# A change to a kernel

A Trainium2 kernel in Tile. Each change is traced through the code before it is run; then its result is given, and at the end why.

## The inputs

From the reference program:

~~~python
D_MODEL = 1024
BATCH = 1
SEQ = 256
DEPTH = 2
N_EVEN = (DEPTH + 1) // 2
N_ODD = DEPTH // 2
EPS = 1e-6
GDN_HEADS = D_MODEL // 256
GDN_DK = 128
GDN_DV = 128
GDN_CONV = 4
GDN_CHUNK = 64
SB_HEADS = D_MODEL // 128
SB_DH = 64
SB_BLOCK = 128
RET_HEADS = D_MODEL // 256
RET_DK = 256
RET_DV = 512
RET_CHUNK = 128
ROPE_BASE = 10000.0
FFN_HIDDEN = ((8 * D_MODEL // 3 + 255) // 256) * 256
GDN_QK = GDN_HEADS * GDN_DK
GDN_VW = GDN_HEADS * GDN_DV
SB_W = SB_HEADS * SB_DH
HYB_SPLITS = (GDN_QK, GDN_QK, GDN_VW, GDN_VW, GDN_HEADS, GDN_HEADS, SB_W, SB_W, SB_W)
HYB_IN = sum(HYB_SPLITS)
CONV_CH = 2 * GDN_QK + GDN_VW
MIX_W = GDN_VW + SB_W
RET_QK = RET_HEADS * RET_DK
RET_VW = RET_HEADS * RET_DV
RET_SPLITS = (RET_QK, RET_QK, RET_VW, RET_VW)
RET_IN = sum(RET_SPLITS)
MIX_WIDTH = D_MODEL
LRU_WIDTH = MIX_WIDTH // 2
LRU_BLOCKS = 8
LRU_BLOCK_DIM = LRU_WIDTH // LRU_BLOCKS
CONV_WIDTH = 4
LRU_C = 8.0
N_HEADS = 8
HEAD_DIM = (MIX_WIDTH - LRU_WIDTH) // N_HEADS
def setup_inputs(seed=0):
    out = dict(first_inputs(seed))
    for name, value in second_inputs(seed + 1).items():
        if name != "x":
            out[name + "_2"] = value
    return out
def setup_inputs(seed=0):
    import zlib
    import numpy as np
    out = dict(_drawn_inputs(seed))
    spreads = {}
    factors = {'sb_q_norm': 4.908,
     'sb_k_norm': 5.047,
     'lru_ba_2': 24.877,
     'lru_bx_2': 8.0,
     'cmp_pos_k_2': 33.556,
     'cmpk_b1_2': 50.342,
     'cmpk_b2_2': 64.0,
     'cmp_pos_v_2': 4.536,
     'cmpv_b1_2': 6.725,
     'cmpv_b2_2': 4.46,
     'gn_lru_g_2': 5.456,
     'gn_nsa_g_2': 5.116}
    for name, (base, spread) in spreads.items():
        noise = np.random.default_rng([zlib.crc32(name.encode()), seed]).standard_normal(out[name].shape)
        drawn = base * np.exp(spread * noise) if base else spread * noise
        out[name] = __import__('jax').numpy.asarray(drawn.astype(out[name].dtype))
    for name, factor in factors.items():
        out[name] = (out[name] * factor).astype(out[name].dtype)
    return out
~~~

## The kernel

This version passes the check below. Parts that the changes do not touch are left out, as marked.

~~~python
import numpy as np
import contextlib
import concourse.bass as bass
import concourse.tile as tile
from concourse import mybir
D, T, HID, NE = 1024, 256, 2816, 22
PAR = []
for _l in range(2):
    PAR += [(f"ada_b{_l}", 48), (f"nm{_l}", 8), (f"nf{_l}", 8)]
PAR += [("hconv", 48), ("sbq", 1), ("sbk", 1)]
for _l in range(2):
    PAR += [(f"bin{_l}", 16), (f"cw{_l}", 16), (f"cb{_l}", 4), (f"ba{_l}", 4), (f"bx{_l}", 4),
# ... lines 13 to 41 left out
def constants():
# ... lines 43 to 56 left out
    G = {}
# ... lines 58 to 70 left out
    R = {}
# ... lines 72 to 85 left out
    N = {}
# ... lines 87 to 102 left out
def _const_arrays():
    arrs, at = {}, {}
# ... lines 105 to 110 left out
        at[name] = o
    return arrs, at
def pack(I):
    I = {k: np.asarray(v) for k, v in I.items()}
    A, _ = _const_arrays()
# ... lines 116 to 124 left out
    order = []
# ... lines 126 to 138 left out
    fm, tm, gt, wo, bd, cw1 = [], [], [], [], [], []
# ... lines 140 to 148 left out
    for l in range(2):
# ... lines 150 to 178 left out
        par[f"posk{l}"] = np.concatenate([I["cmp_pos_k_2"][l].T] * 2)
        par[f"posv{l}"] = np.concatenate([I["cmp_pos_v_2"][l].T] * 2)
# ... lines 181 to 187 left out
    A["sec_fm"], A["sec_tm"], A["sec_g"] = np.stack(fm), np.stack(tm), np.stack(gt)
    A["sec_out"], A["sec_bd"], A["cmp_w1"] = np.stack(wo), np.stack(bd), np.stack(cw1)
    A["par"] = np.concatenate([par[n] for n, _ in PAR], axis=1)
    A["row"] = np.concatenate([row[n] for n, _ in ROW])[None]
    A["lnrow"] = np.stack([np.stack([I[n][l] for n in ("ln1_g_2", "ln1_b_2", "ln2_g_2", "ln2_b_2")]) for l in range(2)])
# ... lines 193 to 199 stand in the diff
U32 = mybir.dt.uint32
BF16 = mybir.dt.bfloat16
F16 = mybir.dt.float16
AF = mybir.ActivationFunctionType
ALU = mybir.AluOpType
PSUM = bass.MemoryType.PSUM
# ... lines 206 to 211 stand in the diff
        for o in others:
            next(o, None)
    for o in others:
        for _ in o:
            pass
def twice(steps):
    for _ in steps:
        next(steps, None)
        yield
class Body:
    def __init__(self, tc, I, out, stages=ALL_STAGES):
        self.tc, self.nc, self.I, self.out, self.stages = tc, tc.nc, I, out, stages
        self.at = _const_arrays()[1]
# ... lines 225 to 230 left out
    def con(self, name, t=None, table="k_base"):
        o, w = self.at[table][name]
        return (self.BASE if t is None else t)[:, o:o + w]
    def load_const(self, pool, table, after=None):
# ... lines 235 to 238 left out
    def load(self, t, a, after=None):
        if after is None:
            self.nc.scalar.dma_start(t, a)
        else:
            with self.tc.issue_after(after.ins):
# ... lines 244 to 251 stand in the diff
        hi = self.HL.tile([128, 1024], F32R, name="whi", tag="whi")
        lo = self.HL.tile([128, 1024], F32R, name="wlo", tag="wlo")
        with self.behind("act"):
            self.last_hi = self.nc.scalar.activation(hi[:, :n], src, AF.Copy)
        with self.behind("dve"):
            self.last_split = self.nc.vector.tensor_sub(lo[:, :n], src, hi[:, :n].bitcast(F32))
        return hi, lo
    def behind(self, engine):
        n, ins = self.fence[engine]
        self.fence[engine] = (n - 1, ins)
        return self.tc.issue_after(ins) if 0 <= n < self.FENCED else contextlib.nullcontext()
    def units(self, ap, n):
        for i in range(0, n, 2):
            t = self.load2(ap[i:i + 2])
            for j in range(2):
                yield self.split(t[:, j, :])
    def fm_product(self, out, unit):
        nc = self.nc
        whi, wlo = unit
        for k in range(8):
            a, b = whi[:, k * 128:(k + 1) * 128], wlo[:, k * 128:(k + 1) * 128]
            nc.tensor.matmul(out, a, self.hhi[:, k, :], start=(k == 0), stop=False)
            nc.tensor.matmul(out, a, self.hlo[:, k, :], start=False, stop=False)
            nc.tensor.matmul(out, b, self.hhi[:, k, :], start=False, stop=(k == 7))
    def tm_product(self, outs, unit, j, kc, cols, nunits):
        nc = self.nc
        whi, wlo = unit
# ... lines 279 to 288 left out
    def narrow(self, W, w, n):
        nc = self.nc
        hi = W.tile([128, 8 * n], F32R, name="nhi", bufs=1)
        lo = W.tile([128, 8 * n], F32R, name="nlo", bufs=1)
# ... lines 293 to 304 left out
        for ti in range(2):
            nc.tensor.transpose(out[:, ti, :], t[:, ti * 128:(ti + 1) * 128], self.ident[0:n, 0:n])
        yield out
    def out_product(self, outs, unit, ahi, alo, first, last, tis=(0, 1), halves=(0, 1)):
        nc = self.nc
        whi, wlo = unit
        for ti in tis:
            xh, xl = ahi[:, ti * 128:(ti + 1) * 128], alo[:, ti * 128:(ti + 1) * 128]
            for half in halves:
                s = slice(half * 512, half * 512 + 512)
                nc.tensor.matmul(outs[ti][half], xh, whi[:, s], start=first, stop=False)
                nc.tensor.matmul(outs[ti][half], xh, wlo[:, s], start=False, stop=False)
            for half in halves:
                s = slice(half * 512, half * 512 + 512)
                nc.tensor.matmul(outs[ti][half], xl, whi[:, s], start=False, stop=last)
    def out_tail(self, acc, tail):
        for ti in range(2):
            for half in range(2):
                for i, (unit, ahi, alo) in enumerate(tail):
                    self.out_product(acc, unit, ahi, alo, False, i == len(tail) - 1, tis=(ti,), halves=(half,))
    def acc4(self):
        return [[self.ps([128, 512], "a") for _ in range(2)] for _ in range(2)]
    def rsqrt(self, pool, src, n, scale, eps, name):
        nc = self.nc
        r = pool.tile([128, n], F32, name=name)
        nc.vector.tensor_scalar(r, src, scale, eps, op0=ALU.mult, op1=ALU.add)
        nc.gpsimd.tensor_tensor(r, r, self.con("mhalf")[:, 0:1].to_broadcast([128, n]), op=ALU.pow)
        return r
    def rsqrt2(self, pool, halves, eps, name):
        nc = self.nc
        r = pool.tile([128, 1], F32, name=name)
# ... lines 336 to 342 stand in the diff
            if k % 8 == 0:
                p4 = {i: self.ps([128, 2, 2, 128]) for i in range(k, min(k + 8, nk), 2)}
                for ti in range(2):
                    for i, p in p4.items():
                        for q in range(2):
                            if diag is None:
                                nc.tensor.transpose(p[:, q, ti, :], src(ti, i + q), self.ident)
                            else:
                                nc.tensor.matmul(p[:, q, ti, :], src(ti, i + q), diag[ti], start=True, stop=True)
            pv = p4[k].rearrange("p a b c -> p a (b c)")
            d = slice(first + k, first + k + 2)
            if scale is None:
# ... lines 355 to 361 stand in the diff
                                               scale=scale[:, c:c + 1])
                dve = nc.vector.tensor_copy(hi[:, d, :], f)
                nc.vector.tensor_sub(lo[:, d, :], f, hi[:, d, :].bitcast(F32))
# ... lines 365 to 382 stand in the diff
        self.rms = []
        for ti in range(2):
            ss = P.tile([128, 2], F32, name="nss", tag="nss")
            for half in range(2):
                s = slice(half * 512, half * 512 + 512)
                x = self.X[:, ti, s]
                t = P.tile([128, 512], F32, name="gres", tag="gres")
                if acc is not None:
                    nc.vector.tensor_mul(t, acc[ti][half], gt[:, s])
                    nc.vector.tensor_add(x, x, t)
                if norm:
                    nc.scalar.activation(t, x, AF.Square, scale=1.0 / 32, accum_out=ss[:, half:half + 1])
# ... lines 395 to 399 left out
    def mod_norm(self, gain, sc, sh):
# ... lines 401 to 407 left out
        self.to_fm(lambda ti, k: self.X[:, ti, k * 128:(k + 1) * 128], 8, self.hhi, self.hlo, scale=g, bias=sh,
                   diag=self.rms)
        self.rms = []
    def ada_steps(self, l, groups, paired=False, pool=None):
        nc = self.nc
        mod = self.mod.setdefault(l, {})
        for i in groups:
            mod[i] = self.MOD.tile([128, 8], F32, name=f"mod{l}_{i}")
        order = [(i, c) for c in range(0, 8, 2) for i in groups] if paired else [(i, c) for i in groups for c in range(0, 8, 2)]
        for i, c in order:
            m, j = mod[i], i * 8 + c
            t2 = self.load2(self.I["ada"][l, j:j + 2]) if pool is None else None
            for q in range(2):
# ... lines 421 to 425 left out
                nc.vector.scalar_tensor_tensor(t, t, 1.0, self.crow, op0=ALU.mult, op1=ALU.mult,
                                               accum_out=m[:, c + q:c + q + 1])
# ... lines 428 to 431 left out
        t = self.GT.tile([128, 1024], F32, name="gt", tag="gt")
        for half in range(2):
# ... lines 434 to 440 left out
    def out_all(self, acc, ap, hi, lo, n, first=0):
        U = {}
        order = [(first + i) % n for i in range(n)]
# ... lines 444 to 452 left out
        self.out_tail(acc, [(U[c], hi[c], lo[c]) for c in order[-2:]])
    def hyb(self):
        nc, tc, I = self.nc, self.tc, self.I
        m = self.mod[0]
        self.mod_norm(self.par("nm0"), m[1], m[0])
        with tc.tile_pool(name="hy", bufs=1) as P, tc.tile_pool(name="hw", bufs=2) as W:
# ... lines 459 to 471 left out
            def conv(p, ch, dst):
# ... lines 473 to 476 left out
                acc = W.tile([128, 256], F32, name="cacc")
# ... lines 478 to 483 left out
            def squares(ss, src, cols, n):
                s = W.tile([128, 256], F32, name="sqr")
                nc.scalar.activation(s, src, AF.Square)
                def sums():
# ... lines 488 to 519 left out
            def others():
# ... lines 521 to 583 left out
            gt = self.gate_row(0, 2)
            self.new_m()
            mhi, mlo = self.mhi, self.mlo
            self.gdn_out(P, O[0], norms[0], vb0[0], sg, mhi, mlo)
            acc = self.acc4()
            hi = [mhi[:, c, :] for c in range(4)] + [shi[:, c, :] for c in range(4)]
            lo = [mlo[:, c, :] for c in range(4)] + [slo[:, c, :] for c in range(4)]
# ... lines 591 to 598 left out
        nc.scalar.activation(ax, ax, AF.Exp, scale=-1.0)
# ... lines 600 to 605 left out
        nc.scalar.activation(ax, ax, AF.Ln, bias=self.con("one"))
# ... lines 607 to 632 left out
        tri, ident = self.con("tri"), self.ident
# ... lines 634 to 641 left out
        D, LT, AT, X, XT, vb = [], [], [], [], [], []
# ... lines 643 to 746 left out
        pv = self.ps([128, 4, 128], "a")
# ... lines 748 to 834 left out
        nc, I = self.nc, self.I
        m = self.mod[l]
        self.mod_norm(self.par(f"nf{l}"), m[4], m[3])
        with self.tc.tile_pool(name="ff", bufs=2) as W:
# ... lines 839 to 842 left out
    def ffn_loop(self, l, extra, W):
        nc, I = self.nc, self.I
        gt = None
        acc = self.acc4()
        raw_out, prev = None, None
        tail = []
        for j in range(23):
            if j < 22:
# ... lines 851 to 856 left out
                a = W.tile([128, 256], F32, name="fa")
                nc.scalar.activation(a, p[:, 0, :], AF.Silu)
                nc.vector.tensor_mul(a, a, p[:, 1, :])
                ahi = W.tile([128, 256], F32R, name="fah", bufs=3)
                alo = W.tile([128, 256], F32R, name="fal", bufs=3)
# ... lines 862 to 864 left out
            if prev is not None:
                i, ro, ahi, alo = prev
# ... lines 867 to 873 left out
        for _ in extra:
            pass
        gt = self.gate_row(l, 5)
        self.out_tail(acc, tail)
        self.x_norm(acc, gt, norm=(l == 0))
    def ret(self, ada=()):
        nc, tc, I = self.nc, self.tc, self.I
        m = self.mod[1]
        self.mod_norm(self.par("nm1"), m[1], m[0])
        with tc.tile_pool(name="re", bufs=1) as P, tc.tile_pool(name="rw", bufs=2) as W:
# ... lines 884 to 916 left out
            for h in range(4):
# ... lines 918 to 920 left out
                v = W.tile([128, 2, 512], F32, name="rv")
# ... lines 922 to 930 left out
                for ti in range(2):
                    next(extra, None)
                    d = W.tile([128, 512], F32, name="rdump", tag="rsil")
                    nc.vector.scalar_tensor_tensor(d, o[:, ti, h, :], 1.0, o[:, ti, h, :], op0=ALU.mult, op1=ALU.mult,
                                                   accum_out=ss[:, ti, h:h + 1])
# ... lines 936 to 950 left out
            gt = self.gate_row(1, 2)
            acc = self.acc4()
            self.out_all(acc, I["ret_out"], [ohi[:, c, :] for c in range(16)], [olo[:, c, :] for c in range(16)], 16)
            self.x_norm(acc, gt)
    def mix(self, l):
        nc, tc, I = self.nc, self.tc, self.I
        self.x_to_h()
        par = lambda n: self.par(f"{n}{l}")
        with tc.tile_pool(name="mx", bufs=1) as P, tc.tile_pool(name="mw", bufs=2) as W:
# ... lines 960 to 962 left out
            bias = par("bin")
# ... lines 964 to 969 left out
            gw = P.tile([128, 192], F32, name="sgw")
# ... lines 971 to 1023 left out
            for part in (0, 1):
# ... lines 1025 to 1035 left out
                acc = [[self.ps([128, 512]) for _ in range(2)] for _ in range(2)]
                c0 = 4 * part
                self.out_all(acc, I["sec_out"][l, c0:c0 + 4], [yhi[:, c0 + c, :] for c in range(4)],
                             [ylo[:, c0 + c, :] for c in range(4)], 4)
                for ti in range(2):
                    for half in range(2):
                        s = slice(half * 512, half * 512 + 512)
                        rc = r[:, ti:ti + 1]
                        if part == 0:
                            nc.vector.tensor_scalar(z[:, ti, s], self.X[:, ti, s], ALPHA, None, op0=ALU.mult)
                            nc.vector.scalar_tensor_tensor(z[:, ti, s], acc[ti][half], rc, z[:, ti, s],
                                                           op0=ALU.mult, op1=ALU.add)
                        else:
                            nc.vector.scalar_tensor_tensor(z[:, ti, s], acc[ti][half], rc, z[:, ti, s],
                                                           op0=ALU.mult, op1=ALU.add,
                                                           accum_out=zs[:, ti, half:half + 1])
                            self.layer_norm(z, zs, l, 0, ti, half)
# ... lines 1053 to 1059 stand in the diff
        stats = self.ln_stats(z, zs, ti, half, zn)
        if half == 0:
            return
        mean, r = stats
        nc.vector.tensor_scalar(zn[:, ti, :], z[:, ti, :], mean, None, op0=ALU.add)
        d = P.tile([128, 128], F32, name="nrd", tag=f"nrd{ti}", bufs=1)
        nc.vector.tensor_scalar(d, self.ident, r[:, 0:1], None, op0=ALU.mult)
        diag.append(d)
        rs.append(r)
    def ln_stats(self, z, zs, ti, half, dump):
        nc, P = self.nc, self.WK
        s = slice(half * 512, half * 512 + 512)
# ... lines 1072 to 1076 left out
        nc.scalar.activation(dump[:, ti, s], z[:, ti, s], AF.Square, bias=m[:, 0:1], scale=1.0 / 32,
                             accum_out=var[:, half:half + 1])
        if half == 0:
            return
        nc.vector.tensor_scalar(m[:, 1:2], zs[:, ti, 0:1], zs[:, ti, 1:2], -1.0 / 1024, op0=ALU.add, op1=ALU.mult)
        nc.vector.tensor_sub(m[:, 2:3], zs[:, ti, 0:1], zs[:, ti, 1:2])
        nc.vector.tensor_scalar(m[:, 2:3], m[:, 2:3], m[:, 2:3], -1.0 / 1048576, op0=ALU.mult, op1=ALU.mult)
        r = P.tile([128, 1], F32, name="lnr", tag="lnr")
        nc.vector.tensor_scalar(m[:, 2:3], m[:, 2:3], 1e-5, None, op0=ALU.add)
        nc.vector.tensor_scalar(r, var[:, 0:1], var[:, 1:2], m[:, 2:3], op0=ALU.add, op1=ALU.add)
# ... lines 1087 to 1093 stand in the diff
        return G
    def finish(self, z, zs, l, which, ti, half):
        nc = self.nc
        if ti == half == 0:
            self.last_rows, self.stats = self.ln_rows(l, which), []
        stats = self.ln_stats(z, zs, ti, half, self.X)
        if half == 1:
            self.stats.append(stats)
# ... lines 1102 to 1108 stand in the diff
                nc.vector.scalar_tensor_tensor(y[:, ti, s], z[:, ti, s], mean, G[:, 0, s], op0=ALU.add, op1=ALU.mult)
        for ti, (mean, r) in enumerate(self.stats):
            for s in halves:
                nc.vector.scalar_tensor_tensor(y[:, ti, s], y[:, ti, s], r, G[:, 1, s], op0=ALU.mult, op1=ALU.add)
                nc.sync.dma_start(self.out[0, ti * 128:ti * 128 + 128, s], y[:, ti, s])
    def settle(self):
        if self.pending is None:
            return
        nc = self.nc
        z, rs = self.pending[0], self.pending[4]
        l, which = self.pend_rows
        G = self.ln_rows(l, which)
        with self.tc.issue_after(self.last_split.ins):
            for ti in range(2):
                nc.vector.scalar_tensor_tensor(self.X[:, ti, :], z[:, ti, :], rs[ti], G[:, 0, :], op0=ALU.mult, op1=ALU.mult)
                nc.vector.tensor_add(self.X[:, ti, :], self.X[:, ti, :], G[:, 1, :])
        self.pending = None
# ... lines 1126 to 1173 left out
        nc.scalar.activation(ab, ab, AF.Exp, scale=-1.0)
        nc.scalar.activation(ab, ab, AF.Ln, bias=self.con("one"))
# ... lines 1176 to 1215 left out
        nc.scalar.activation(th, th, AF.Sqrt, scale=0.25)
# ... lines 1217 to 1233 left out
    def nsa(self, P, W, q, kbd, vs, kcb, vcb, gts, distr, slope, yf):
# ... lines 1235 to 1252 left out
        for ti in range(2):
# ... lines 1254 to 1256 left out
        def weights(c, ti):
            nk, d0 = 128 * (ti + 1), 128 * ti
# ... lines 1259 to 1262 left out
            for b in range(2):
# ... lines 1264 to 1267 left out
                for g in range(2):
                    nc.scalar.activation(s[:, g, b, 0:nk], p[:, g, 0:nk], AF.Exp, bias=mx[:, b, g:g + 1],
                                         accum_out=sm[:, g, b:b + 1])
# ... lines 1271 to 1298 left out
        for c in range(4):
            for ti in range(2):
                cur = weights(c, ti)
                if c == 0 and ti == 0:
                    for half in range(2):
                        pt = self.ps([64, 4, 128], "a")
                        for i in range(4):
                            j = 4 * half + i
                            nc.tensor.transpose(pt[:, i, :], sc[:, 2 * j:2 * j + 2, :].rearrange("p a b -> p (a b)"), self.ident)
                        nc.scalar.activation(cT[:, 4 * half:4 * half + 4, :], pt, AF.Copy)
                if prev is not None:
                    values(*prev)
                if ti == 0:
                    po = self.ps([128, 256], "a")
                prev = (c, ti, po, cur)
                yield
        values(*prev)
# ... lines 1316 to 1351 stand in the diff
                    with tc.issue_after(self.last_hi.ins):
# ... lines 1353 to 1400 stand in the diff
                        s = slice(half * 512, half * 512 + 512)
                        nc.vector.scalar_tensor_tensor(z[:, ti, s], self.X[:, ti, s], ALPHA, acc[ti][half],
                                                       op0=ALU.mult, op1=ALU.add, accum_out=zs[:, ti, half:half + 1])
                        (self.finish if l else self.layer_norm)(z, zs, l, 1, ti, half)
    def scores(self, l, P, W):
        nc, I = self.nc, self.I
        sk = W.tile([128, 256], F32, name="subk", bufs=1)
        nc.sync.dma_start(sk, I["subk"][l])
        U = self.units(I["wq"][l], 16)
        best = [(P.tile([128, 8, 2, 16], F32, name=f"tm{ti}"), P.tile([128, 8, 2, 16], U32, name=f"tix{ti}"))
                for ti in range(2)]
        def keys(i, qt):
            p2 = self.ps([128, 2, 128], "a")
            for ti in range(2):
# ... lines 1415 to 1424 stand in the diff
            self.fm_product(p, next(U))
            qt = W.tile([128, 256], F32, name="pq")
            nc.scalar.activation(qt, p, AF.Copy)
# ... lines 1428 to 1439 stand in the diff
        nc.vector.max(m[:, 0:8], src)
        nc.vector.max_index(ix[:, 0:8], m[:, 0:8], src)
        nc.vector.match_replace(t[:, :n], m[:, 0:8], src, -3.0e38)
        nc.vector.max(m[:, 8:16], t[:, :n])
        nc.vector.max_index(ix[:, 8:16], m[:, 8:16], t[:, :n])
    def topk(self, P, W, best, ti, pace):
        nc = self.nc
        m, ix = best[ti]
# ... lines 1448 to 1450 left out
        for at, i, ni, nj in ((0, 0, 1, 16), (16, 1, 7, 8), (72, 8, 8, 1)):
            d = cand[:, :, at:at + ni * nj].rearrange("p h (i j) -> p h i j", j=nj)
            nc.vector.tensor_tensor(d, m[:, :, 0, i:i + ni, None].to_broadcast([128, 8, ni, nj]),
                                    m[:, :, 1, None, 0:nj].to_broadcast([128, 8, ni, nj]), op=ALU.add)
# ... lines 1455 to 1461 left out
        fi, fs = (W.tile([128, 128], F32, name=n, bufs=1) for n in ("tfi", "tfs"))
# ... lines 1463 to 1467 left out
        nc.vector.tensor_scalar(fs, fi, 8.0, 8.0, op0=ALU.mult, op1=ALU.add)
        nc.vector.scalar_tensor_tensor(fs, fi, 16.0, fs, op0=ALU.mult, op1=ALU.min)
        nc.vector.scalar_tensor_tensor(fs, fi, 64.0, fs, op0=ALU.add, op1=ALU.min)
        nc.vector.tensor_tensor(fb[:, 1].rearrange("p a b -> p (a b)"), cif, fs, op=ALU.subtract)
        out = W.tile([128, 3, 128], F32, name="tout", bufs=1)
        for z in range(2):
# ... lines 1474 to 1478 left out
            nc.vector.tensor_tensor(out[:, z, :], eq[:, 0].rearrange("p a b -> p (a b)"),
                                    eq[:, 1].rearrange("p a b -> p (a b)"), op=ALU.add)
            pace(self.DEC)
        e = out[:, 2, :].rearrange("p (k h) -> p k h", h=8)
        nc.vector.tensor_tensor(e, cv, cv[:, 0:1, :].to_broadcast([128, 16, 8]), op=ALU.subtract)
        nc.scalar.activation(e, e, AF.Exp)
        sm = W.tile([128, 8], F32, name="tsm")
        nc.vector.tensor_reduce(sm, e.rearrange("p k h -> p h k"), axis=mybir.AxisListType.X, op=ALU.add)
# ... lines 1487 to 1505 stand in the diff
            nc.vector.tensor_tensor(AB, iota4[:, None].to_broadcast([128, 2, 128, 4]),
                                    hk[:, 0:2, None, t].to_broadcast([128, 2, 128, 4]), op=ALU.is_equal)
            nc.vector.tensor_tensor(B2, AB[:, 1, None].to_broadcast([128, 2, 128, 4]),
                                    hk[:, 2:4, None, t].to_broadcast([128, 2, 128, 4]), op=ALU.mult)
            if late is not None:
                late()
            pace(self.QUAD)
            def late(AB=AB, B2=B2, quad=quad):
                if quad % 4 == 0:
                    self.gst = W.tile([128, 128, 16], F32, name="gst")
                p = self.ps([128, 4, 128], "a")
                for j in range(4):
                    for i in range(2):
                        nc.tensor.matmul(p[:, j, :], AB[:, 0, :, j], B2[:, i, :, j], start=(i == 0), stop=(i == 1))
                q = quad % 4 * 4
                nc.scalar.activation(self.gst[:, :, q:q + 4].rearrange("p b t -> p t b"), p, AF.Copy,
                                     scale=1.0 / GATE_UNIT)
# ... lines 1523 to 1546 stand in the diff
            self.X = CP.tile([128, 2, 1024], F32, name="X")
            self.PAR = CP.tile([128, NPAR], F32, name="par")
            self.BASE = CP.tile([128, I["k_base"].shape[1]], F32, name="k_base")
            self.ident = self.con("ident")
            self.ROW = CP.tile([128, NROW], F32, name="row")
# ... lines 1552 to 1558 stand in the diff
                    nc.scalar.activation(self.crow, self.crow, AF.Silu)
                    nc.scalar.dma_start(self.PAR, I["par"])
                    self.mod = {}
                    first = self.ada_steps(0, (1, 0) if "hyb" in S else range(6), paired="hyb" in S)
                    next(first)
                    next(first)
                    at = self.last_load
                    self.load(self.X, I["x"].rearrange("(a p) d -> p a d", p=128), at)
                    self.load(self.BASE, I["k_base"], at)
                    if "hyb" in S:
                        self.x_norm()
                    for _ in first:
                        pass
                    if "hyb" in S:
# ... lines 1573 to 1578 left out
                    if "ret" in S or "ffn1" in S:
                        if "ffn0" not in S:
                            for _ in self.ada_steps(1, (1, 0, 2)):
                                pass
                    if "mix0" in S:
                        for l in range(2):
                            self.lru_columns(l)
                    if "ret" in S:
                        self.ret([(1, (4, 3, 5))])
                    elif "ffn1" in S:
                        for _ in self.ada_steps(1, (4, 3, 5)):
                            pass
                    if "ffn1" in S:
                        self.ffn(1)
            else:
# ... lines 1594 to 1604 stand in the diff
            if "peer1" not in S:
                for ti in range(2):
                    nc.sync.dma_start(self.out[0, ti * 128:ti * 128 + 128, :], self.X[:, ti, :])
    def start_loads(self):
        nc, I = self.nc, self.I
        nc.scalar.dma_start(self.BASE, I["k_base"])
        nc.scalar.dma_start(self.X, I["x"].rearrange("(a p) d -> p a d", p=128))
# ... lines 1612 to 1618 left out
    I = {k[3:-5]: nc.dram_tensor(k, v.shape, mybir.dt.from_np(v.dtype), kind="ExternalInput").ap()
         for k, v in arrays.items()}
# ... lines 1621 to 1625 left out
~~~

## The check

Each version is built for the chip and then run in the instruction-level simulator with its race detector on. The run must end, and the outputs must be finite and agree with the reference within bounds. A version can fail by a data race, a semaphore race, a deadlock, NaN or inf, wrong values, a read of memory that it has not written, or a refusal by the build. The simulator fills memory that was never written with NaN and refuses most reads of bytes that still belong to an earlier tile. Tile gives a tile its slot at its first write; tiles of one tag take their slots in the order in which the code first writes them, while other ready work may be reordered; a deadlock over slots is found when the kernel is built.

## Change 1, to the kernel above

~~~diff
--- before.py
+++ after.py
@@ -193,7 +193,8 @@
     A["wq"] = np.stack([fm_units(I["peer_wq_2"][l]) for l in range(2)])
     A["subk"] = I["peer_subkeys_2"].transpose(0, 3, 1, 2).reshape(2, 128, 256)
     A["pu"] = I["peer_u_2"].reshape(2, 128, 128, 8, 128).transpose(0, 2, 4, 3, 1).reshape(2, 128, 128, 1024)
-    A["pv"] = I["peer_v_2"].reshape(2, 128, 64, 2048).transpose(0, 2, 1, 3)
+    for n, k in (("pv", "peer_v_2"), ("pur", "peer_u_2")):
+        A[n] = I[k].reshape(2, 128, 128, 1024).transpose(0, 2, 1, 3).reshape(32768, 1024)
     return {k: np.ascontiguousarray(v) for k, v in A.items()}
 F32 = mybir.dt.float32
 F32R = mybir.dt.float32r
@@ -206,6 +207,7 @@
 DRAM = bass.MemoryType.DRAM
 ALPHA = 4.0 ** 0.25
 GATE_UNIT = 2.0 ** 15
+RAWS, BIGS = 3, 2
 ALL_STAGES = ("hyb", "ffn0", "ret", "ffn1", "mix0", "peer0", "mix1", "peer1")
 def weave(main, *others):
     for _ in main:
@@ -244,8 +246,8 @@
                 self.nc.sync.dma_start(t, a)
     def ps(self, shape, tag="r", dt=F32):
         return (self.PA if tag == "a" else self.PR).tile(shape, dt, name="ps_" + tag, tag=tag)
-    def load2(self, ap):
-        t = self.RAW.tile([128, 2, 1024], F32, name="raw", tag="raw")
+    def load2(self, ap, pool=None):
+        t = (pool or self.RAW).tile([128, 2, 1024], F32, name="raw", tag="raw")
         self.last_load = self.nc.sync.dma_start(t, ap.rearrange("u p f -> p u f"))
         return t
     def split(self, src, n=1024, pool=None, tag="w"):
@@ -336,7 +338,7 @@
         nc.vector.tensor_scalar(r, halves[:, 0:1], halves[:, 1:2], eps, op0=ALU.add, op1=ALU.add)
         nc.gpsimd.tensor_tensor(r, r, self.con("mhalf"), op=ALU.pow)
         return r
-    def to_fm(self, src, nk, hi, lo, scale=None, bias=None, first=0, diag=None, fence=True):
+    def to_fm(self, src, nk, hi, lo, scale=None, bias=None, first=0, diag=None, fence=True, full=None):
         nc = self.nc
         p4 = {}
         for k in range(0, nk, 2):
@@ -355,7 +357,7 @@
                 act = nc.scalar.activation(hi[:, d, :], pv, AF.Copy)
                 dve = nc.vector.tensor_sub(lo[:, d, :], pv, hi[:, d, :].bitcast(F32))
             else:
-                f = self.WK.tile([128, 2, 256], F32, name="fmf", tag="fmf")
+                f = self.WK.tile([128, 2, 256], F32, name="fmf", tag="fmf") if full is None else full[:, d, :]
                 for q in range(2):
                     c = k + q
                     act = nc.scalar.activation(f[:, q, :], pv[:, q, :], AF.Identity, bias=bias[:, c:c + 1],
@@ -365,18 +367,19 @@
             if fence and k == self.FENCE:
                 self.fence = {"act": (self.FENCED, act.ins), "dve": (self.FENCED, dve.ins)}
     def new_m(self):
-        self.mhi = self.HT.tile([128, 8, 256], F32R, name="mhi", tag="hhi")
-        self.mlo = self.HT.tile([128, 8, 256], F32R, name="mlo", tag="hlo")
+        m = self.HT.tile([128, 2, 8, 256], F32R, name="mm", tag="hh")
+        self.mhi, self.mlo = m[:, 0], m[:, 1]
     def new_h(self):
-        self.hhi = self.HT.tile([128, 8, 256], F32R, name="hhi", tag="hhi")
-        self.hlo = self.HT.tile([128, 8, 256], F32R, name="hlo", tag="hlo")
-    def x_to_h(self):
+        self.hh = self.HT.tile([128, 2, 8, 256], F32R, name="hh", tag="hh")
+        self.hhi, self.hlo = self.hh[:, 0], self.hh[:, 1]
+    def x_to_h(self, full=None):
         self.new_h()
         if self.pending is None:
             self.to_fm(lambda ti, k: self.X[:, ti, k * 128:(k + 1) * 128], 8, self.hhi, self.hlo)
         else:
             z, g, b, diag, _ = self.pending
-            self.to_fm(lambda ti, k: z[:, ti, k * 128:(k + 1) * 128], 8, self.hhi, self.hlo, scale=g, bias=b, diag=diag)
+            self.to_fm(lambda ti, k: z[:, ti, k * 128:(k + 1) * 128], 8, self.hhi, self.hlo, scale=g, bias=b, diag=diag,
+                       full=full)
     def x_norm(self, acc=None, gt=None, norm=True):
         nc = self.nc
         P = self.WK
@@ -1053,7 +1056,7 @@
     def layer_norm(self, z, zs, l, which, ti, half):
         nc, P = self.nc, self.WK
         if ti == half == 0:
-            zn = self.ZN.tile([128, 2, 1024], F32, name="zn", tag="zn")
+            zn = self.BIG.tile([128, 2, 1024], F32, name="zn", tag="big")
             self.pending = (zn, self.par(f"l{which + 1}g{l}"), self.par(f"l{which + 1}b{l}"), [], [])
             self.pend_rows = (l, which)
         zn, _, _, diag, rs = self.pending
@@ -1087,7 +1090,7 @@
         nc.gpsimd.tensor_tensor(r, r, self.con("mhalf"), op=ALU.pow)
         return m[:, 1:2], r
     def ln_rows(self, l, which):
-        G = self.LN.tile([128, 2, 1024], F32, name="lngb", tag="lngb")
+        G = self.BIG.tile([128, 2, 1024], F32, name="lngb", tag="big")
         for i in range(2):
             self.load(G[:, i, :], self.I["lnrow"][l, 2 * which + i:2 * which + i + 1, :].to_broadcast([128, 1024]),
                       self.last_load)
@@ -1102,7 +1105,7 @@
         if not ti == half == 1:
             return
         G = self.last_rows
-        y = self.ZN.tile([128, 2, 1024], F32, name="zn", tag="zn")
+        y = self.BIG.tile([128, 2, 1024], F32, name="zn", tag="big")
         halves = [slice(half * 512, half * 512 + 512) for half in range(2)]
         for ti, (mean, r) in enumerate(self.stats):
             for s in halves:
@@ -1316,36 +1319,90 @@
         yield
     def peer(self, l):
         nc, tc, I = self.nc, self.tc, self.I
-        AHEAD, GB = self.AHEAD, 8
+        N, AHEAD, GB = self.DENSE, self.AHEAD, 8
+        SP, NB = T - N, N // 16
         with tc.tile_pool(name="pg", bufs=1, space=DRAM) as DG, tc.tile_pool(name="pz", bufs=1) as Z, \
-                tc.tile_pool(name="ps", bufs=2) as S, tc.tile_pool(name="pa", bufs=AHEAD + 1) as A:
-            G = DG.tile([16, 128, 2048], F32, name="G")
-            SP = DG.tile([128, 128, 256], F32, name="SP")
-            hk = Z.tile([128, 4, 256], F16, name="hk")
-            self.x_to_h()
+                tc.tile_pool(name="pu", bufs=2) as RU, tc.tile_pool(name="pf", bufs=5) as R, tc.tile_pool(name="pa", bufs=AHEAD + 1) as A:
+            G = DG.tile([NB, 128, 2048], F32, name="G")
+            hk = Z.tile([128, 4, N], F16, name="hk")
+            hf = Z.tile([128, 8, 256], F32, name="hf")
+            self.x_to_h(hf)
             acts, ru = {}, {}
-            def u_phase(b, spill=False):
+            def u_load(b):
                 if b % 2 == 0:
-                    ru[0] = self.load2(I["pu"][l, b:b + 2])
-                w = ru[0][:, b % 2, :]
-                p = self.ps([128, 256])
-                self.fm_product(p, self.split(w))
-                a = S.tile([128, 16, 16], F32, name="spact") if spill else A.tile([128, 16, 16], F32, name="pact")
-                nc.scalar.activation(a.rearrange("p a b -> p (a b)"), p, AF.Gelu_apprx_tanh)
-                if not spill:
-                    acts[b] = a
-                else:
-                    nc.scalar.dma_start(SP[b], a.rearrange("p a b -> p (a b)"))
+                    ru[0] = self.load2(I["pu"][l, b:b + 2], RU)
+                return ru[0][:, b % 2, :]
+            def u_whole(b):
+                w = u_load(b)
+                p = self.ps([128, N])
+                for k in range(8):
+                    nc.tensor.matmul(p, w[:, k * 128:(k + 1) * 128], hf[:, k, 0:N], start=(k == 0), stop=(k == 7))
+                acts[b] = A.tile([128, NB, 16], F32, name="pact")
+                nc.scalar.activation(acts[b].rearrange("p a b -> p (a b)"), p, AF.Gelu_apprx_tanh)
+            def u_split(b):
+                whi, wlo = self.split(u_load(b))
+                p = self.ps([128, 2, N])
+                for k in range(8):
+                    s = slice(k * 128, (k + 1) * 128)
+                    nc.tensor.matmul(p, whi[:, s], self.hh[:, :, k, 0:N], start=(k == 0), stop=False, skip_group_check=True)
+                    nc.tensor.matmul(p[:, 0, :], wlo[:, s], self.hhi[:, k, 0:N], start=False, stop=(k == 7),
+                                     skip_group_check=True)
+                a = acts[b] = A.tile([128, NB, 16], F32, name="pact")
+                af = a.rearrange("p a b -> p (a b)")
+                nc.scalar.activation(af, p[:, 0, :], AF.Copy)
+                nc.vector.tensor_add(af, af, p[:, 1, :])
+                nc.scalar.activation(af, af, AF.Gelu_apprx_tanh)
+            few = Z.tile([128, SP], U32, name="fidx")
+            fg = Z.tile([128, SP], F32, name="fgate")
+            fx = Z.tile([128, 1024], F32, name="fx", tag="fx")
+            fs = Z.tile([128, SP], F32, name="fs")
+            pair = Z.tile([128, SP], F32, name="fpair")
+            nc.vector.tensor_add(pair, self.ident[:, 0:SP], self.ident[:, SP:2 * SP])
+            sums = {}
+            def few_tokens():
+                order = [(z, j) for z in range(2) for j in range(SP)]
+                def fetch(i):
+                    z, j = order[i]
+                    r = R.tile([128, 1024], F32, name="frow")
+                    nc.gpsimd.indirect_dma_start(out=r, out_offset=None, in_=I["pv" if z else "pur"],
+                                                 in_offset=bass.IndirectOffsetOnAxis(few[:, j:j + 1], 0),
+                                                 element_offset=l * 16384 * 1024)
+                    return r
+                wait = [fetch(i) for i in range(4)]
+                for i, (z, j) in enumerate(order):
+                    r = wait.pop(0)
+                    if z == 0:
+                        nc.vector.scalar_tensor_tensor(r, r, 1.0, fx, op0=ALU.mult, op1=ALU.mult, accum_out=fs[:, j:j + 1])
+                        if j % 16 == 15:
+                            s = fs[:, j - 15:j + 1]
+                            nc.scalar.activation(s, s, AF.Gelu_apprx_tanh)
+                            nc.vector.tensor_mul(s, s, fg[:, j - 15:j + 1])
+                    elif j == 0:
+                        fa = sums[0] = Z.tile([128, 1024], F32, name="fa", tag="fx")
+                        nc.vector.tensor_scalar(fa, r, fs[:, 0:1], None, op0=ALU.mult)
+                    else:
+                        nc.vector.scalar_tensor_tensor(fa, r, fs[:, j:j + 1], fa, op0=ALU.mult, op1=ALU.add)
+                    if i + 4 < len(order):
+                        wait.append(fetch(i + 4))
+                    yield
+            others = few_tokens()
+            due = [0, 0.0]
+            def pace(spare):
+                due[1] += spare
+                while due[1] > 0 and due[0] < AHEAD:
+                    due[1] -= self.UNIT
+                    u_whole(due[0])
+                    due[0] += 1
             with tc.tile_pool(name="pt", bufs=1) as P:
-                due = [self.FIRST, 0.0]
-                def pace(spare):
-                    due[1] += spare
-                    while due[1] > 0 and due[0] < self.MOST:
-                        due[1] -= self.UNIT
-                        u_phase(due[0], due[0] >= AHEAD)
-                        due[0] += 1
-                with tc.tile_pool(name="psw", bufs=2) as W:
-                    best = self.scores(l, P, W)
+                with tc.tile_pool(name="hlw", bufs=2) as self.HL, tc.tile_pool(name="psw", bufs=2) as W:
+                    best, rest = self.scores(l, P, W)
+                    self.settle()
+                    for s in (0, SP):
+                        nc.scalar.activation(fx[s:s + SP, :], self.X[SP:2 * SP, 1, :], AF.Copy)
+                    pace(self.FIRST * self.UNIT)
+                    for r in rest:
+                        self.top16(W, *r, 128)
+                        pace(self.RANK)
                 with tc.tile_pool(name="ptw", bufs=2) as W:
                     self.ranks = P.tile([128, 16, 16, 8], BF16, name="ranks")
                     iota4 = P.tile([128, 128, 4], F16, name="iota4")
@@ -1353,48 +1410,68 @@
                         nc.scalar.activation(self.ranks.rearrange("p i a b -> p i (a b)"),
                                              self.con("iota")[:, 0:16, None].to_broadcast([128, 16, 128]), AF.Copy)
                         nc.scalar.activation(iota4, self.con("iota")[:, :, None].to_broadcast([128, 128, 4]), AF.Copy)
-                    for b in range(self.FIRST):
-                        u_phase(b)
-                    for ti in range(2):
-                        self.turn(W, self.topk(P, W, best, ti, pace), hk, ti)
-                        self.gbuild(W, iota4, hk, G, ti, pace)
-                made = max(due[0] + self.REST, AHEAD)
-                made += made % 2
-                for b in range(due[0], made):
-                    u_phase(b, b >= AHEAD)
-            with tc.tile_pool(name="pm", bufs=2) as W:
-                acc = self.acc4()
-                gt, rv, tail = None, None, []
+                    out = self.topk(P, W, best, 1, pace)
+                    t = slice(SP, 2 * SP)
+                    for z, at in enumerate((0, SP)):
+                        c = slice(z * SP, z * SP + SP)
+                        nc.vector.scalar_tensor_tensor(few[at:at + SP, :], out[t, 1, c], 128.0, out[t, 0, c],
+                                                       op0=ALU.mult, op1=ALU.add)
+                        nc.scalar.activation(fg[at:at + SP, :], out[t, 2, c], AF.Copy)
+                    self.turn(W, out, hk, 1, N - 128)
+                    out = self.topk(P, W, best, 0, pace)
+                    self.turn(W, out, hk, 0, 128)
+                with tc.tile_pool(name="gw", bufs=2) as W:
+                    early = [0]
+                    def both(spare):
+                        pace(spare)
+                        early[0] += 1
+                        if early[0] % 4 == 0 and early[0] <= 4 * self.EARLY:
+                            next(others)
+                            pace(1.2)
+                    self.gbuild(W, iota4, hk, G, range(N // 4), both)
+                    for b in range(due[0], AHEAD):
+                        u_whole(b)
+            acc = [self.ps([128, 2, N], "a") for _ in range(4)]
+            with tc.tile_pool(name="hlu", bufs=3) as self.HL, tc.tile_pool(name="pm", bufs=2) as W:
+                gt, rv = None, None
                 for b in range(128):
-                    if b == 72:
-                        self.settle()
-                    n = b + AHEAD - self.LAG
-                    if AHEAD <= n < made:
-                        acts[n] = A.tile([128, 16, 16], F32, name="pact")
-                        nc.sync.dma_start(acts[n].rearrange("p a b -> p (a b)"), SP[n])
-                    elif made <= n < 128:
-                        u_phase(n)
+                    n = b + AHEAD
+                    if n < 128:
+                        u_split(n)
                     if b % 2 == 0:
-                        rv = self.RAW.tile([128, 2, 1024], F32, name="raw", tag="raw")
-                        nc.sync.dma_start(rv.rearrange("p u f -> p (u f)"), I["pv"][l, b // 2])
+                        rv = self.load2(I["pv"].rearrange("(x a) f -> x a f", a=128)[l * 128 + b:l * 128 + b + 2])
                     if b % GB == 0:
-                        gt = W.tile([128, 16, GB, 16], F32, name="gtile")
+                        gt = W.tile([128, NB, GB, 16], F32, name="gtile")
                         nc.sync.dma_start(gt.rearrange("p a b c -> p a (b c)"),
                                           G[:, :, b * 16:(b + GB) * 16].rearrange("a p f -> p a f"))
                     a = acts.pop(b)
                     nc.vector.tensor_mul(a, a, gt[:, :, b % GB, :])
-                    af = a.rearrange("p a b -> p (a b)")
-                    ahi = W.tile([128, 256], F32R, name="pah")
-                    alo = W.tile([128, 256], F32R, name="pal")
-                    nc.scalar.activation(ahi, af, AF.Copy)
-                    nc.vector.tensor_sub(alo, af, ahi.bitcast(F32))
-                    unit = self.split(rv[:, b % 2, :])
-                    if b < 126:
-                        self.out_product(acc, unit, ahi, alo, b == 0, False)
+                    for c in range(8):
+                        nc.tensor.matmul(acc[c // 2][:, c % 2, :], rv[:, b % 2, c * 128:(c + 1) * 128],
+                                         a.rearrange("p a b -> p (a b)"), start=(b == 0 and c % 2 == 0), stop=(b == 127),
+                                         skip_group_check=True)
+                    next(others, None)
+                for _ in others:
+                    pass
+            with tc.tile_pool(name="pe", bufs=1) as W:
+                back = W.tile([128, 8, N], F32, name="pback")
+                for i in range(4):
+                    d = back[:, 2 * i:2 * i + 2, :]
+                    if i % 2:
+                        nc.vector.tensor_copy(d, acc[i])
                     else:
-                        tail.append((unit, ahi, alo))
-                self.out_tail(acc, tail)
-                z = W.tile([128, 2, 1024], F32, name="pz_", bufs=1)
+                        nc.scalar.activation(d, acc[i], AF.Copy)
+                acc = self.acc4()
+                for half in range(2):
+                    s = slice(half * 512, half * 512 + 512)
+                    for c in range(4):
+                        nc.tensor.transpose(acc[0][half][:, c * 128:(c + 1) * 128], back[:, 4 * half + c, 0:128], self.ident)
+                for half in range(2):
+                    s = slice(half * 512, half * 512 + 512)
+                    nc.tensor.matmul(acc[1][half][SP:2 * SP, :], pair, sums[0][:, s], start=True, stop=True)
+                    for c in range(4):
+                        nc.tensor.transpose(acc[1][half][0:SP, c * 128:(c + 1) * 128], back[:, 4 * half + c, 128:N], self.ident)
+                z = W.tile([128, 2, 1024], F32, name="pz_")
                 zs = W.tile([128, 2, 2], F32, name="pzs", bufs=1)
                 for ti in range(2):
                     for half in range(2):
@@ -1415,10 +1492,10 @@
                 nc.tensor.matmul(p2[:, ti, :], qt[:, ti * 128:(ti + 1) * 128], sk[:, (i % 2) * 128:(i % 2) * 128 + 128],
                                  start=True, stop=True)
             for ti in range(2):
-                s = W.tile([128, 128], F32, name="psc", bufs=8)
+                s = W.tile([128, 128], F32, name=f"psc{ti}", bufs=8)
                 nc.scalar.activation(s, p2[:, ti, :], AF.Copy)
-                ranked.append((s, *(a[:, i // 2, i % 2, :] for a in best[ti])))
-        ranked = []
+                ranked[ti].append((s, *(a[:, i // 2, i % 2, :] for a in best[ti])))
+        ranked = [[], []]
         late = None
         for i in range(16):
             p = self.ps([128, 256])
@@ -1428,12 +1505,13 @@
             if late is not None:
                 keys(*late)
             late = (i, qt)
-            while len(ranked) > 4:
-                self.top16(W, *ranked.pop(0), 128)
+            for ti, most in ((1, 2), (0, 6)):
+                while len(ranked[ti]) > most:
+                    self.top16(W, *ranked[ti].pop(0), 128)
         keys(*late)
-        for r in ranked:
+        for r in ranked[1]:
             self.top16(W, *r, 128)
-        return best
+        return best, ranked[0]
     def top16(self, W, src, m, ix, n):
         nc = self.nc
         t = W.tile([128, 128], F32, name="tk")
@@ -1487,19 +1565,19 @@
         nc.vector.reciprocal(sm, sm)
         nc.vector.tensor_mul(e, e, sm[:, None, :].to_broadcast([128, 16, 8]))
         return out
-    def turn(self, W, out, hk, ti):
+    def turn(self, W, out, hk, ti, n):
         nc = self.nc
         p = self.ps([128, 3, 128], "a")
         for z in range(3):
             nc.tensor.transpose(p[:, z, :], out[:, z, :], self.ident)
-        t = slice(ti * 128, ti * 128 + 128)
-        nc.scalar.activation(hk[:, 0:2, t], p[:, 0:2, :], AF.Copy)
-        nc.scalar.activation(hk[:, 2, t], p[:, 2, :], AF.Copy, scale=GATE_UNIT)
-        nc.vector.scalar_tensor_tensor(hk[:, 3, t], p[:, 2, :], GATE_UNIT, hk[:, 2, t], op0=ALU.mult, op1=ALU.subtract)
-    def gbuild(self, W, iota4, hk, G, ti, pace):
+        t = slice(ti * 128, ti * 128 + n)
+        nc.scalar.activation(hk[:, 0:2, t], p[:, 0:2, 0:n], AF.Copy)
+        nc.scalar.activation(hk[:, 2, t], p[:, 2, 0:n], AF.Copy, scale=GATE_UNIT)
+        nc.vector.scalar_tensor_tensor(hk[:, 3, t], p[:, 2, 0:n], GATE_UNIT, hk[:, 2, t], op0=ALU.mult, op1=ALU.subtract)
+    def gbuild(self, W, iota4, hk, G, quads, pace):
         nc = self.nc
         late = None
-        for quad in range(32 * ti, 32 * ti + 32):
+        for quad in quads:
             t = slice(quad * 4, quad * 4 + 4)
             AB = W.tile([128, 2, 128, 4], F16, name="gAB")
             B2 = W.tile([128, 2, 128, 4], F16, name="gB2")
@@ -1523,24 +1601,23 @@
                 if quad % 4 == 3:
                     nc.scalar.dma_start(G[quad // 4], self.gst.rearrange("p b t -> p (b t)"))
         late()
-    FIRST = 8
     FENCE = 2
     FENCED = 1
-    AHEAD = 52
-    MOST = 90
-    UNIT = 1.3
-    TOP = 0.9
-    DEC = 8.0
-    QUAD = 0.85
-    REST = 6
-    LAG = 3
+    DENSE = 192
+    FIRST = 6
+    AHEAD = 48
+    UNIT = 2.6
+    RANK = 1.4
+    TOP = 1.2
+    DEC = 5.0
+    QUAD = 0.6
+    EARLY = 12
     def run(self):
         nc, tc, I = self.nc, self.tc, self.I
         S = self.stages
         self.pending, self.rms = None, []
         self.fence = {"act": (-1, None), "dve": (-1, None)}
         with tc.tile_pool(name="cp", bufs=1) as CP, \
-                tc.tile_pool(name="raw", bufs=3) as self.RAW, tc.tile_pool(name="hl", bufs=3) as self.HL, \
                 tc.tile_pool(name="ht", bufs=1) as self.HT, \
                 tc.tile_pool(name="pa_", bufs=4, space=PSUM) as self.PA, \
                 tc.tile_pool(name="pr_", bufs=4, space=PSUM) as self.PR:
@@ -1552,7 +1629,8 @@
             self.S4 = CP.tile([128, 2, 2, 4], F32, name="s4")
             first = [n for n in S if n in ("hyb", "ffn0", "ret", "ffn1")]
             if first:
-                with tc.tile_pool(name="mod", bufs=1) as self.MOD, tc.tile_pool(name="gtp", bufs=1) as self.GT, \
+                with tc.tile_pool(name="raw", bufs=3) as self.RAW, tc.tile_pool(name="hl", bufs=3) as self.HL, \
+                        tc.tile_pool(name="mod", bufs=1) as self.MOD, tc.tile_pool(name="gtp", bufs=1) as self.GT, \
                         tc.tile_pool(name="wk", bufs=2) as self.WK:
                     self.crow = self.MOD.tile([128, 1024], F32, name="crow")
                     nc.sync.dma_start(self.crow, I["c"].to_broadcast([128, 1024]))
@@ -1594,11 +1672,12 @@
                 self.start_loads()
                 for l in range(2):
                     self.lru_columns(l)
-            with tc.tile_pool(name="wk2", bufs=2) as self.WK, tc.tile_pool(name="zn", bufs=1) as self.ZN, \
-                    tc.tile_pool(name="lnp", bufs=1) as self.LN:
+            with tc.tile_pool(name="raw2", bufs=RAWS) as self.RAW, tc.tile_pool(name="wk2", bufs=2) as self.WK, \
+                    tc.tile_pool(name="big", bufs=BIGS) as self.BIG:
                 for l in range(2):
                     if f"mix{l}" in S:
-                        self.mix(l)
+                        with tc.tile_pool(name="hl", bufs=3) as self.HL:
+                            self.mix(l)
                     if f"peer{l}" in S:
                         self.peer(l)
                 self.settle()
~~~

### Trace

1. The diff, in order.
 - `pack`: `pv` and the new `pur` become [32768, 1024].
 - `RAWS, BIGS = 3, 2` are added, and `load2` takes a pool.
 - `to_fm`/`x_to_h` take `full`.
 - `mhi/mlo` and `hhi/hlo` become halves of one tile, tag `hh`.
 - Pools `ZN` and `LN` merge into `BIG`, tag `big`.
 - `peer`: 192 dense tokens (`N`), 64 tokens by row gather, new pools `pu`, `pf`, `hlw`, `hlu`, `gw`, `pe`, no DRAM spill, transposed accumulators in the four `a` banks.
 - `scores`: two `ranked` lists. `turn` and `gbuild`: a width and a quad range.
 - `run`: new constants, `RAW` and `HL` opened more narrowly.

2. Row order. Expert e = 128·i + s. `.transpose(0, 2, 1, 3).reshape(32768, 1024)` puts it in row l·16384 + 128·s + i. The dense load takes x = l·128 + b with a = i on partitions, so b is s. `pu` was indexed [l, s, d, k, i], and the U product gives partition i for block b = s. These agree. The gather index is `out[t, 1, c]` · 128 + `out[t, 0, c]`. Which of the two is i? In `gbuild`, `AB[:, 0, :, j]` is the stationary operand, so value 0 becomes the partition, i; value 1 is the free index b = s. The index is right. It stays at or below 16383, exact in FP32, and `element_offset=l * 16384 * 1024` adds the layer, so the largest row is 32767, within bounds.

3. `hf`. `self.x_to_h(hf)` writes it only if `pending` is set; `mix` ends in `self.layer_norm(z, zs, l, 0, ti, half)`, which sets it. The slices `full[:, d, :]` are [128, 2, 256] for k = 0, 2, 4, 6, so all eight rows are written. `u_whole` reads `hf[:, k, 0:N]`, all of it written.

4. Tag `hh`, one slot. Can `mm` be written while `hh` still has readers? The old tags `hhi` and `hlo` also had one buffer each, so `mhi` already waited for all `hhi` readers and `mlo` for all `hlo` readers. The joint tile waits for both. The only new cycle would need a read of old lo ordered after the first write of new hi; `to_fm` makes hi and lo pairwise after its source, and the printed products consume hi and lo together. Part of `mix` and `gdn_out` is left out, so this closes only for the printed lines.

5. Tag `big`, two slots. Order: zn(mix0), lngb(peer0 settle), zn(peer0), lngb(mix1), zn(mix1), lngb(peer1), then lngb and y in `finish`. In peer0, zn is live when lngb arrives: two slots suffice. After `settle` neither is read again, since `self.pending = None` and both were last read by its vector operations. In `finish`, G takes one slot and y the other, both free. No third tile is live.

6. `settle` moves to after `scores`. It uses `self.last_split.ins`, set in `scores` by `split`, in `issue_after`; that order points backwards. `fx[s:s + SP, :]` copies `self.X[SP:2 * SP, 1, :]` afterwards, so tokens 192 to 255 hold the normalised values, in both partition halves. Starts 64 to 0 and 64 to 64 cover 64 partitions; ScalarE has one input here.

7. `scores`. `keys` adds one entry per list for each i. List 0 reaches 7, then pops to 6; the final `keys(*late)` makes 7, within `bufs=8`. List 1 peaks at 3. The seven left over are ranked inside the `psw` pool, before `topk` reads `best[0]`; `best[1]` is complete on return.

8. U blocks. `pace(self.FIRST * self.UNIT)` with 15.6 gives six blocks. `due[0] < AHEAD` caps at 48, and `for b in range(due[0], AHEAD)` fills the rest. The pair load continues through `ru[0]`, since every block is visited in order. In the main loop b = 0 makes block 48, even, and loads. Live `pact`: b to b+48, 49 tiles, equal to `AHEAD + 1`. At b = 80, n = 128 stops.

9. `u_split` bank: [128, 2, 192] is 1536 bytes. k = 0 starts over both halves in one 384-column product, then `wlo` adds to half 0. Half 1 never gets `stop=True`; the Trainium skill's PSUM page says `last_mm` has no observable effect. Half 0 holds hi·hi + lo·hi, half 1 hi·lo, and they are summed. `tensor_add(af, af, p[:, 1, :])` has one PSUM input and follows the activation through `af`, so the two engines do not meet in the bank.

10. Output accumulators. `start=(b == 0 and c % 2 == 0)`: c = 0 clears the bank's bits and writes columns 0 to 191; c = 1 finds clear bits and overwrites columns 192 to 383. At b = 1 both add. This is the idiom of one `first_mm` per bank with disjoint columns. The products are issued in that order on TensorE. The PSUM page has matmuls complete in program order. While the four `a` banks are held, `u_split` uses tag `r` and the gather work uses no PSUM: no slot deadlock.

11. Gather pool `pf`, 5 slots. Four fetches, then at trip i one is consumed and one more requested: at most 5 live. Index tile `few` is written on partitions 0–63 and 64–127 before `gbuild` first calls `next(others)`. Its two SBUF inputs both start at partition 64, so the vector quadrant hazard is absent. Trip 15 applies gelu and gates to `fs[:, 0:16]`; trip 63 closes 48 to 63; trip 64 creates `fa` in tag `fx`. Is `fx` still needed then? Its last reader is trip 63, so the slot frees. There are 12 early trips (48 calls, every fourth), then 116 more inside the 128-block loop; the 128 trips complete, and `sums[0]` exists.

12. `turn`/`gbuild`. `self.turn(W, out, hk, 1, N - 128)` writes columns 128:192 and the second call 0:128. `tout` has one buffer; the readers of the first `out` (`few`, `fg`, `turn`) precede the second `topk`. Quads 0 to 47 write `G[0..11]`, NB = 12. `gt` then reads [128, 12, 128], all written.

13. Tail. `back` receives all four accumulators before `acc4` takes their slots. Transposes of `back[:, 4 * half + c, 128:N]` give 64 rows on partitions 0–63. The product with `pair` goes to 64–127, stationary 64 columns, start partition 64, a legal column tile. `pair` adds p and p+64, matching the two rank halves. Both share row tile 0 and lie in different quadrants, so no bits or bytes are disturbed. All 512 columns of every acc tile are written before z reads them.

14. Space in KiB, largest visible moment, `scores`: X 8, HT 16, RAW 24, BIG 16, Z about 14.5, `pu` 16, `pf` 20, `pact` 36.75, `pt` 9, `hlw` 24, `psw` about 12, WK about 6, roughly 202 before PAR, BASE and ROW. The widths of those three are left out, so the total cannot be formed; about 208 is usable. The main loop is smaller: `pt` and `psw` are gone and `gtile` adds 12. This remains the open risk.

15. Weighing. No fault was found in order, slots, bits, indices or bounds. The riskiest new access is the gather by `few`, closed by its two half writes ahead of `gbuild` and by the row formula matching `pur`/`pv`. Remaining doubts are SBUF space in `scores` and the builder's acceptance of the indirect form and of the partition-64 output. The forecast is a pass.

Verdict before the run: it passes the check (chance of passing: 77 in 100).

### Result

The version passed the check. It also gave the right result on a Trainium2 chip.

## Why change 1 passed

A near version deadlocked:

~~~text
DeadlockException: Deadlock detected!
Tile zn_23722 (needed by I-23723, InstTensorScalarPtr from kernel.py::1112) is waiting for a slot of tag 'big' of pool 'big' (bufs=2); all of that tag's slots are held by lngb_23692, pz__23689.
If the tiles on a line above must be live at the same time, raise bufs= for their tag or give some of them another tag.
  line 1700, in kernel: with tile.TileContext(nc) as tc:
~~~

From that version to this one:

~~~diff
--- before.py
+++ after.py
@@ -1432,6 +1432,6 @@
                     for b in range(due[0], AHEAD):
                         u_whole(b)
+            acc = [self.ps([128, 2, N], "a") for _ in range(4)]
             with tc.tile_pool(name="hlu", bufs=3) as self.HL, tc.tile_pool(name="pm", bufs=2) as W:
-                acc = [self.ps([128, 2, N], "a") for _ in range(4)]
                 gt, rv = None, None
                 for b in range(128):
@@ -1454,5 +1454,6 @@
                 for _ in others:
                     pass
-                back = self.BIG.tile([128, 8, N], F32, name="pback", tag="big")
+            with tc.tile_pool(name="pe", bufs=1) as W:
+                back = W.tile([128, 8, N], F32, name="pback")
                 for i in range(4):
                     d = back[:, 2 * i:2 * i + 2, :]
@@ -1471,5 +1472,5 @@
                     for c in range(4):
                         nc.tensor.transpose(acc[1][half][0:SP, c * 128:(c + 1) * 128], back[:, 4 * half + c, 128:N], self.ident)
-                z = self.BIG.tile([128, 2, 1024], F32, name="pz_", tag="big")
+                z = W.tile([128, 2, 1024], F32, name="pz_")
                 zs = W.tile([128, 2, 2], F32, name="pzs", bufs=1)
                 for ti in range(2):
~~~

The easiest place to break is tag `big`, which has two slots (`BIGS` is 2). In `finish`, `G` comes from `ln_rows` as `lngb`, and `y` is named `zn`; both carry that tag. The first write of `y` is `nc.vector.scalar_tensor_tensor(y[:, ti, s], z[:, ti, s], mean, G[:, 0, s], ...)`, which reads `z` and `G`, and later writes of `y` read `G` again. So `z`, `G` and `y` are live together.

The near version drew `z` from `self.BIG.tile(... name="pz_", tag="big")`. That makes three live tiles for two slots. The message names them: `zn_23722` waits, while `lngb_23692` and `pz__23689` hold the slots. The first write of `y` needs a slot, but `z` and `G` free theirs only after that write and later writes of `y` have read them. `layer_norm` also makes a `zn`, but it takes no `lngb` before it, so the message fits `finish`.

Here `z = W.tile([128, 2, 1024], F32, name="pz_")` sits in pool `pe`, so only `lngb` and `y` share the tag. `back` moved to `pe` as well, but the message does not list it. The rule, more live tiles than `bufs`, comes from the message and from the code's `finish`.

The trace in hindsight. Step 5 decided it: "In `finish`, G takes one slot and y the other" is right. It did not say that this holds only because `z` lies outside tag `big`, and step 15 called the gather the riskiest access instead.

Step 14 is false: "`hlw` 24". The pool has `bufs=2` and two tags of 4 KiB, so it takes 16, and its list sums to about 194, not "roughly 202".

Step 8 is false in one harmless count: in floating point `6 * 2.6` comes out slightly above 15.6, so `due[1]` is still just above zero after six subtractions of 2.6, and `pace(self.FIRST * self.UNIT)` makes seven blocks, not six. The cap at `AHEAD` and the filling loop hold either way.

The passing build settles the doubts about space and about the builder accepting the indirect form and the partition-64 output; the chip run gave the right result. Steps 4 and 14 rested partly on left-out lines.

To carry over. When tiles of several pools are merged under one tag, list for each consumer every tile of that tag that its first write reads and count the new tile too; in the near version's `finish` that means `z`, `lngb` and `y` against `bufs=2`.
